# A change to a kernel

A Trainium2 kernel in raw Bass. Each change is traced through the code before it is run; then its result is given, and at the end why.

## The inputs

From the reference program:

~~~python
D_MODEL = 1024
BATCH = 1
SEQ = 1024
DEPTH = 1
POOL_WIDTH = D_MODEL // 2
POOL_WINDOWS = (2, 4, 8, 16)
POOL_GROUP = POOL_WIDTH // len(POOL_WINDOWS)
LRU_WIDTH = D_MODEL - POOL_WIDTH
LRU_HEADS = 8
LRU_HEAD_DIM = LRU_WIDTH // LRU_HEADS
CONV_WIDTH = 4
LRU_C = 8.0
MIX_WIDTH = POOL_WIDTH + LRU_WIDTH
IN_WIDTH = POOL_WIDTH + 2 * LRU_WIDTH
D_FF = ((8 * D_MODEL // 3 + 255) // 256) * 256
EPS = 1e-6
kernel_name = "hymba_pool_rglru_block"
_drawn_inputs = setup_inputs
def setup_inputs(seed: int = 0) -> dict:
    key = jax.random.key(seed)
    ks = jax.random.split(key, 24)
    f32 = jnp.float32
    def nrm(k, shape, fan_in):
        return jax.random.normal(k, shape, f32) * (fan_in ** -0.5)
    def gain(k, shape):
        return 1.0 + 0.05 * jax.random.normal(k, shape, f32)
    x = jax.random.normal(ks[0], (BATCH, SEQ, D_MODEL), f32)
    ln1_g = gain(ks[1], (DEPTH, D_MODEL))
    w_in = nrm(ks[2], (DEPTH, D_MODEL, IN_WIDTH), D_MODEL)
    pool_w = nrm(ks[3], (DEPTH, len(POOL_WINDOWS), POOL_GROUP, POOL_GROUP), POOL_GROUP)
    pool_scale = 1.0 + 0.1 * jax.random.normal(ks[4], (DEPTH, POOL_WIDTH), f32)
    conv_w = nrm(ks[5], (DEPTH, CONV_WIDTH, LRU_WIDTH), CONV_WIDTH)
    conv_b = 0.02 * jax.random.normal(ks[6], (DEPTH, LRU_WIDTH), f32)
    w_a = nrm(ks[7], (DEPTH, LRU_HEADS, LRU_HEAD_DIM, LRU_HEAD_DIM), LRU_HEAD_DIM)
    b_a = 0.02 * jax.random.normal(ks[8], (DEPTH, LRU_WIDTH), f32)
    w_i = nrm(ks[9], (DEPTH, LRU_HEADS, LRU_HEAD_DIM, LRU_HEAD_DIM), LRU_HEAD_DIM)
    b_i = 0.02 * jax.random.normal(ks[10], (DEPTH, LRU_WIDTH), f32)
    u = jax.random.uniform(ks[11], (DEPTH, LRU_WIDTH), f32, minval=0.9, maxval=0.999)
    s = u ** (1.0 / LRU_C)
    lam = jnp.log(s) - jnp.log1p(-s)
    gn_pool_g = gain(ks[12], (DEPTH, POOL_WIDTH))
    gn_lru_g = gain(ks[13], (DEPTH, LRU_WIDTH))
    w_out = nrm(ks[14], (DEPTH, MIX_WIDTH, D_MODEL), MIX_WIDTH)
    ln2_g = gain(ks[15], (DEPTH, D_MODEL))
    w_ffn_gate = nrm(ks[16], (DEPTH, D_MODEL, D_FF), D_MODEL)
    w_ffn_up = nrm(ks[17], (DEPTH, D_MODEL, D_FF), D_MODEL)
    w_ffn_down = nrm(ks[18], (DEPTH, D_FF, D_MODEL), D_FF)
    lnf_g = gain(ks[19], (D_MODEL,))
    return {"x": x, "ln1_g": ln1_g, "w_in": w_in, "pool_w": pool_w, "pool_scale": pool_scale,
            "conv_w": conv_w, "conv_b": conv_b, "w_a": w_a, "b_a": b_a, "w_i": w_i, "b_i": b_i,
            "lam": lam, "gn_pool_g": gn_pool_g, "gn_lru_g": gn_lru_g, "w_out": w_out,
            "ln2_g": ln2_g, "w_ffn_gate": w_ffn_gate, "w_ffn_up": w_ffn_up,
            "w_ffn_down": w_ffn_down, "lnf_g": lnf_g}
def setup_inputs(seed=0):
    import zlib
    import numpy as np
    out = dict(_drawn_inputs(seed))
    spreads = {}
    factors = {'b_a': 21.86, 'b_i': 8.0}
    for name, (base, spread) in spreads.items():
        noise = np.random.default_rng([zlib.crc32(name.encode()), seed]).standard_normal(out[name].shape)
        drawn = base * np.exp(spread * noise) if base else spread * noise
        out[name] = __import__('jax').numpy.asarray(drawn.astype(out[name].dtype))
    for name, factor in factors.items():
        out[name] = (out[name] * factor).astype(out[name].dtype)
    return out
~~~

## The kernel

This version passes the check below. Parts that the changes do not touch are left out, as marked.

~~~python
from contextlib import ExitStack
import concourse.bass as bass
from concourse import mybir
F32 = mybir.dt.float32
F32R = mybir.dt.float32r
ALU = mybir.AluOpType
ACT = mybir.ActivationFunctionType
P = 128
KIB = 1024
def hymba_pool_rglru_block(nc, x, ln1_g, w_in, pool_w, pool_scale, conv_w, conv_b, w_a, b_a, w_i, b_i,
                           lam, gn_pool_g, gn_lru_g, w_out, ln2_g, w_gate, w_up, w_down, lnf_g, out):
    S, D = x.shape[1], x.shape[2]
    HALF = S // 2
    TT = S // P
    KT = D // P
    GW = pool_w.shape[1] * pool_w.shape[2]
    GT = GW // P
    TAPS = conv_w.shape[1]
    HD = w_a.shape[2]
    F = w_gate.shape[2]
    FT = F // P
    CH = 2
    NCH = FT // CH
    NH = D // 512
    PAD = 16
    WINDOWS = (2, 4, 8, 16)
    EPS = 1e-6
    LRU_C = 8.0
    COLS = list(range(GT, 2 * GT)) + list(range(GT)) + list(range(2 * GT, 3 * GT))
    NC_IN = len(COLS)
    POOL0, GATE0 = GT, 2 * GT
# ... lines 32 to 38 left out
    with ExitStack() as ctx:
        BASE = (nc.sbuf_base + 255) // 256 * 256
        ctx.enter_context(nc.sbuf_tensor("arena", [P, 207 * 256], F32))
        def at(name, kib, shape, dt=F32):
            return nc.alloc_sbuf_tensor_at(name, shape, dt, offset=BASE + int(kib * KIB))
# ... lines 44 to 50 left out
        sumA = at("sumA", 128, [P, PAD + S])
# ... lines 52 to 84 left out
        tmp = at("tmp", 204.5, [P, 3 * TT])
        gvar = at("gvar", 204.75, [P, 2 * TT])
        gsd = at("gsd", 205, [P, 2 * TT])
        grstd = at("grstd", 205.25, [P, 2 * TT])
# ... lines 89 to 91 left out
        psum = [ctx.enter_context(nc.psum_tensor(f"bank{b}", [P, 512], F32)) for b in range(8)]
        pj, pg, pt = psum[0:4], psum[4:6], psum[6:8]
        def sem(name):
            return ctx.enter_context(nc.semaphore(name))
        x_in = [sem(f"x_in{t}") for t in range(TT)]
# ... lines 97 to 108 left out
        sd_ok = sem("sd_ok")
# ... lines 110 to 113 left out
        u_ok = sem("u_ok")
# ... lines 115 to 125 left out
        var_ok = sem("var_ok")
# ... lines 127 to 142 left out
        proj_ok = sem("proj_ok")
        gates_ok = sem("gates_ok")
        poolmm_ok = sem("poolmm_ok")
        ss_ok = sem("ss_ok")
# ... lines 147 to 154 left out
        NROWS = row
        def v(name, j):
            return vec[:, VEC[name] + j:VEC[name] + j + 1]
        def f32(ap):
            return ap.bitcast(F32)
        def cols(c):
            return slice(c * P, (c + 1) * P)
        def half(i):
            return slice(i * HALF, (i + 1) * HALF)
        def padded(i):
            return slice(PAD + i * HALF, PAD + (i + 1) * HALF)
# ... lines 166 to 168 left out
        ys_lo = [w_lo[0][:, GT * s:GT * (s + 1), :] for s in range(2)]
        t2 = t2b[:]
        down_bank = [*pg, *pt]
        NCONST = 2 + 4 + PAD
        block = ctx.enter_context(nc.Block())
        @block.sync
        def _(sp_q):
            def load_w_in(c):
                if c >= 2:
                    sp_q.wait_ge(w_hi_ok, c - 1)
                    sp_q.wait_ge(w_lo_ok, c - 1)
                sp_q.dma_start(w_raw[:, c % 2], w_in_v[:, :, cols(COLS[c])]).then_inc(w_in_slot[c % 2], 16)
            def load_x(t):
                sp_q.dma_start(h[:, t, :], xf[cols(t), :]).then_inc(x_in[t], 16)
            load_x(0)
            load_x(1)
            sp_q.dma_start(g_row[:], ln1_g.to_broadcast([P, D])).then_inc(grow_in, 16)
            load_x(2)
            load_x(3)
            load_w_in(0)
            for name, src in (("conv_w", conv_w[0].rearrange("t (j p) -> (t j) p", p=P)),
                              ("conv_b", conv_b.rearrange("o (j p) -> (o j) p", p=P)),
                              ("b_a", b_a.rearrange("o (j p) -> (o j) p", p=P)),
                              ("b_i", b_i.rearrange("o (j p) -> (o j) p", p=P)),
                              ("lam", lam.rearrange("o (j p) -> (o j) p", p=P)),
                              ("pool_scale", pool_scale.rearrange("o (j p) -> (o j) p", p=P)),
                              ("gn_pool", gn_pool_g.rearrange("o (j p) -> (o j) p", p=P)),
                              ("gn_lru", gn_lru_g.rearrange("o (j p) -> (o j) p", p=P))):
                sp_q.dma_start(vrows[VEC[name]:VEC[name] + src.shape[0], :], src).then_inc(rows_in, 16)
            for t in range(4, TT):
                load_x(t)
            load_w_in(1)
            sp_q.wait_ge(zeroed, 2)
            for wt, dst in ((w_a, gate_w[0]), (w_i, gate_w[1])):
                blocks = wt[0].rearrange("(j b) c d -> b c j d", b=P // HD)
                for b in range(P // HD):
                    s = slice(b * HD, (b + 1) * HD)
                    sp_q.dma_start(dst[s, :, s], blocks[b]).then_inc(small_in, 16)
            sp_q.dma_start(pool_ws[:], pool_w[0].rearrange("g c d -> c g d")).then_inc(small_in, 16)
            for c in range(2, NC_IN):
                load_w_in(c)
            for q in range(4):
                if q == 0:
                    sp_q.wait_ge(w_hi_ok, NC_IN)
                    sp_q.wait_ge(w_lo_ok, NC_IN)
                else:
                    sp_q.wait_ge(wo_hi_ok, q)
# ... lines 216 to 220 left out
            def load_gu(i, s):
                col = (i * CH + s) * P
                sp_q.dma_start(gu_raw[s][:, 0], w_gate_v[:, :, bass.ds(col, P)]).then_inc(gu_in[s], 16)
                sp_q.dma_start(gu_raw[s][:, 1], w_up_v[:, :, bass.ds(col, P)]).then_inc(gu_in[s], 16)
            def load_dn(i):
                sp_q.dma_start(dn_raw[:], w_down_v[:, bass.ds(i * CH, CH), :]).then_inc(dn_in, 16)
# ... lines 227 to 248 left out
        def _(pool):
            steps = 0
            def step(ins):
                nonlocal steps
                steps += 1
                ins.then_inc(zeroed, 1)
                pool.wait_ge(zeroed, steps)
# ... lines 256 to 261 left out
            for b in (*ub, sumA, sumB):
                pool.memset(b[:, 0:PAD], 0.0).then_inc(consts, 1)
            for t in range(PAD):
                pool.memset(invp[:, t:t + 1], 1.0 / (t + 1)).then_inc(consts, 1)
            def split_w(c):
                pool.wait_ge(w_hi_ok, c + 1)
                pool.tensor_tensor(w_lo[c % 2][:], w_raw[:, c % 2], f32(w_hi[c % 2][:]), ALU.subtract)\
                    .then_inc(w_lo_ok, 1)
            split_w(0)
            split_w(1)
            for c in range(NC_IN):
                j = c - 2
                if 0 <= j < GT:
                    pool.wait_ge(gate_evac, 4 * j + 4)
                    pool.tensor_tensor(ig[:], ig[:], xc[j % 2][:], ALU.mult).then_inc(ix_ok, 1)
                p = c - POOL0 - 2
                if 1 <= p < GT:
                    pool.wait_ge(psq_ok, 2 * p + 2)
                    if p >= 2:
                        pool.wait_ge(ssum_ok, p - 1)
                    pool.tensor_tensor(ssum[0][:], ssum[0][:], rg[:], ALU.add).then_inc(ssum_ok, 1)
                if c + 2 < NC_IN:
                    split_w(c + 2)
            def add_lru_squares(g):
                pool.wait_ge(lsq_ok, g + 1)
                if g >= 2:
                    pool.wait_ge(ssum_ok, GT - 1 + g - 1)
                pool.tensor_tensor(ssum[1][:], ssum[1][:], rg[:], ALU.add).then_inc(ssum_ok, 1)
            for g in range(1, GT - 1):
                add_lru_squares(g)
            for n in range(4 * TT):
                pool.wait_ge(ys_hi_ok, n + 1)
                pool.tensor_tensor(ys_lo[n % 2], y[n // (2 * TT)][:, :, cols(n % TT)], f32(ys_hi[n % 2]),
                                   ALU.subtract).then_inc(ys_lo_ok, 1)
                if n == 1:
                    add_lru_squares(GT - 1)
            def split_gu(n, s):
                pool.wait_ge(gu_hi_ok, n + 1)
                pool.tensor_tensor(gu_lo[s][:], gu_raw[s][:], f32(gu_hi[s][:]), ALU.subtract).then_inc(gu_lo_ok, 1)
            def split_dn(i):
                pool.wait_ge(dn_hi_ok, i + 1)
                pool.tensor_tensor(dn_lo[:], dn_raw[:], f32(dn_hi[:]), ALU.subtract).then_inc(dn_lo_ok, 1)
# ... lines 304 to 311 left out
        def _(act):
            def split_w(c):
                act.wait_ge(w_in_slot[c % 2], 16 * (c // 2 + 1))
                if c >= 2:
                    act.wait_ge(proj_ok, 2 * (c - 1))
                act.copy(w_hi[c % 2][:], w_raw[:, c % 2]).then_inc(w_hi_ok, 1)
            def nT_hi_part(n):
                for b in range(2):
                    act.wait_ge(xT_ok, 2 * n + b + 1)
                    act.copy(nT_hi[:, 4 * b:4 * b + 4, cols(n % TT)],
                             pt[b][:].rearrange("p (k n) -> p k n", k=4)).then_inc(n_hi_ok, 1)
            def squares(n, t, scratch):
                if n > 0:
                    act.wait_ge(sq_ok, n)
                act.activation(scratch, h[:, t, :], ACT.Square, accum_out=ssq[:, n:n + 1]).then_inc(sq_ok, 1)
            def norm_sqrt(n, lo, hi):
                act.wait_ge(var_ok, n)
                act.activation(sd[:, lo:hi], var[:, lo:hi], ACT.Sqrt).then_inc(sd_ok, 1)
            for t in range(4):
                act.wait_ge(x_in[t], 16)
                squares(t, t, sumA[:, PAD:])
            norm_sqrt(1, 0, 4)
            split_w(0)
            for t in range(4):
                nT_hi_part(t)
            for t in range(4, TT):
                act.wait_ge(x_in[t], 16)
                squares(t, t, sumA[:, PAD:])
            norm_sqrt(2, 4, TT)
            act.wait_ge(vT_ok, 1)
            act.copy(vec[:, 0:NROWS], pg[0][:, 0:NROWS]).then_inc(vec_ok, 1)
            for t in range(4, TT):
                nT_hi_part(t)
            split_w(1)
            act.wait_ge(abs_ok, 1)
            act.activation(sp[:, 1], sp[:, 0], ACT.Exp, scale=-1.0).then_inc(exp_ok, 1)
            def evacuate(c, i):
                u = 2 * c + i
                act.wait_ge(proj_ok, u + 1)
                if i == 0 and c >= 2:
                    if c < POOL0 + 2:
                        act.wait_ge(xc_ok, c - 1)
                    elif c < GATE0 + 2:
                        act.wait_ge(d_ok, c - 1 - POOL0)
                    else:
                        act.wait_ge(lmul_ok, c - 1 - GATE0)
                if c < POOL0:
                    if i == 0 and c == 0:
                        act.wait_ge(xT_ok, 2 * TT)
                        act.wait_ge(vec_ok, 1)
                    if i == 0 and c >= 2:
                        act.wait_ge(gates_ok, 4 * (c - 1))
                        act.wait_ge(ix_ok, c - 1)
                    act.copy(ub[c % 2][:, padded(i)], pj[u % 4][:])
                    act.activation(xc[c % 2][:, half(i)], pj[u % 4][:], ACT.Identity,
                                   bias=v("conv_b", c), scale=v("conv_w", (TAPS - 1) * GT + c)).then_inc(u_ok, 1)
                elif c < GATE0:
                    act.copy(ub[c % 2][:, padded(i)], pj[u % 4][:]).then_inc(u_ok, 1)
                else:
                    act.activation(ub[c % 2][:, padded(i)], pj[u % 4][:], ACT.Gelu_apprx_tanh).then_inc(u_ok, 1)
            def sigmoids(j, i):
                for g, (dst, bias) in enumerate(((rg, "b_a"), (ig, "b_i"))):
                    n = 4 * j + 2 * i + g
                    act.wait_ge(gates_ok, n + 1)
                    if i == 0 and g == 0 and j > 0:
                        act.wait_ge(scan_ok, j)
                    act.activation(dst[:, half(i)], pg[n % 2][:], ACT.Sigmoid, bias=v(bias, j)).then_inc(gate_evac, 1)
            def decay(j):
                act.wait_ge(gate_evac, 4 * j + 4)
                if j == 0:
                    act.wait_ge(decay_ok, 2)
                act.activation(t2, rg[:], ACT.Tanh, scale=sp[:, 6, j:j + 1]).then_inc(t2_ok, 1)
                act.activation(ag[:], rg[:], ACT.Exp, scale=sp[:, 7, j:j + 1]).then_inc(a_ok, 1)
            def root(j):
                act.wait_ge(clamp_ok, j + 1)
                act.activation(t2, t2, ACT.Sqrt).then_inc(sqrt_ok, 1)
            def pool_squares(p):
                for i in range(2):
                    w = 2 * p + i
                    act.wait_ge(poolmm_ok, w + 1)
                    if w == 0:
                        act.wait_ge(scan_ok, GT)
                    if p >= 2 and i == 0:
                        act.wait_ge(ssum_ok, p - 1)
                    dst = ssum[0] if p == 0 else rg
                    act.activation(dst[:, half(i)], pg[w % 2][:], ACT.Square, scale=v("pool_scale", p))\
                        .then_inc(psq_ok, 1)
            def lru_squares(g):
                act.wait_ge(lmul_ok, g + 1)
                if g >= 1:
                    act.wait_ge(ssum_ok, GT - 1 + g - 1)
                dst = ssum[1] if g == 0 else rg
                act.activation(dst[:], y[1][:, g, :], ACT.Square).then_inc(lsq_ok, 1)
            def split_wo(q):
                act.wait_ge(wo_in, 16 * (q + 1))
                if q == 0:
                    act.wait_ge(poolmm_ok, 2 * GT)
                elif q == 1:
                    act.wait_ge(ss_ok, 2)
                else:
                    act.wait_ge(op_ok, TT * (q - 1))
                act.copy(wo_hi[q % 2][:], wo_raw).then_inc(wo_hi_ok, 1)
            for c in range(NC_IN):
                if 0 <= c - 2 < GT:
                    sigmoids(c - 2, 1)
                    decay(c - 2)
                evacuate(c, 0)
                if 0 <= c - 2 < GT:
                    root(c - 2)
                if 0 <= c - POOL0 - 2 < GT:
                    pool_squares(c - POOL0 - 2)
                evacuate(c, 1)
                if c + 2 < NC_IN:
                    split_w(c + 2)
                if 0 <= c - 1 < GT:
                    sigmoids(c - 1, 0)
                if c - 1 >= GATE0:
                    lru_squares(c - 1 - GATE0)
                if c == NC_IN - 2:
                    split_wo(0)
            def group_sqrt(g):
                act.wait_ge(var_ok, 2 + g + 1)
                act.activation(gsd[:, g * TT:(g + 1) * TT], gvar[:, g * TT:(g + 1) * TT], ACT.Sqrt).then_inc(sd_ok, 1)
            def y_hi_part(n):
                if n == 0:
                    act.wait_ge(proj_ok, 2 * (NC_IN - 1))
                    act.wait_ge(pool_y, 2 * GT)
                if n == 2 * TT:
                    act.wait_ge(lru_y, GT)
                if n >= 2:
                    act.wait_ge(op_ok, n - 1)
                act.copy(ys_hi[n % 2], y[n // (2 * TT)][:, :, cols(n % TT)]).then_inc(ys_hi_ok, 1)
            def split_gu(i, s):
                act.wait_ge(gu_in[s], (i + 1) * 32)
                if isinstance(i, int) and i == 0:
                    act.wait_ge(op_ok, TT * (3 + s))
                else:
                    act.wait_ge(gu_ok, (i - 1) * (2 * CH) + (2 * s + 2))
                act.copy(gu_hi[s][:], gu_raw[s][:]).then_inc(gu_hi_ok, 1)
            for n in range(3 * TT + 1):
                y_hi_part(n)
                if n == 0:
                    group_sqrt(0)
                    lru_squares(GT - 1)
                if n == 5:
                    group_sqrt(1)
                    split_wo(1)
                if n == TT + 1:
                    split_wo(2)
                if n == 2 * TT + 1:
                    split_wo(3)
            for m in range(TT + 4):
                if m < TT - 1:
                    y_hi_part(3 * TT + m + 1)
                if m == 1:
                    split_gu(0, 0)
                if 1 <= m <= TT:
                    act.wait_ge(op_evac, 3 * TT + m)
                    squares(TT + m - 1, m - 1, ub[0][:, PAD:])
                    norm_sqrt(4 + m, TT + m - 1, TT + m)
                if m == TT + 1:
                    split_gu(0, 1)
                if m >= 4:
                    nT_hi_part(TT + m - 4)
            def swiglu(i, s, hh):
                g = i * (2 * CH) + (2 * s + hh)
                act.wait_ge(gu_ok, g + 1)
                if not (isinstance(i, int) and i == 0 and s == 0):
                    act.wait_ge(hf_ok, g - 1)
                act.activation(silu[hh][:], pj[2 * hh][:], ACT.Silu).then_inc(silu_ok, 1)
                act.wait_ge(hf_ok, g + 1)
                act.copy(hT_hi[:, s, half(hh)], hf[hh][:]).then_inc(hT_hi_ok, 1)
# ... lines 484 to 500 left out
            for m in range(TT):
                act.wait_ge(d_evac, NH * (TT * (NCH - 1) + m + 1))
                squares(2 * TT + m, m, fin_sq[:])
                norm_sqrt(4 + TT + m + 1, 2 * TT + m, 2 * TT + m + 1)
        @block.vector
        def _(dve):
            steps = 0
            def step(ins):
                nonlocal steps
                steps += 1
                ins.then_inc(dve_step, 1)
                dve.wait_ge(dve_step, steps)
            def rsqrt(var_, sd_, out_, tmp_):
                step(dve.reciprocal(out_, sd_))
                step(dve.tensor_tensor(tmp_, out_, out_, ALU.mult))
                step(dve.tensor_tensor(tmp_, tmp_, var_, ALU.mult))
                step(dve.tensor_scalar(tmp_, tmp_, -0.5, 1.5, ALU.mult, ALU.add))
                step(dve.tensor_tensor(out_, out_, tmp_, ALU.mult))
            def variance(lo, hi):
                dve.wait_ge(sq_ok, hi)
                dve.tensor_scalar(var[:, lo:hi], ssq[:, lo:hi], 1.0 / D, EPS, ALU.mult, ALU.add).then_inc(var_ok, 1)
            def norm_rsqrt(n, lo, hi):
                dve.wait_ge(sd_ok, n)
                rsqrt(var[:, lo:hi], sd[:, lo:hi], rstd[:, lo:hi], tmp[:, lo:hi])
            def normalise(n, xs):
                if n % TT >= 2:
                    dve.wait_ge(xT_ok, 2 * (n - 1))
                if n == 0:
                    dve.wait_ge(grow_in, 16)
                if n == TT:
                    dve.wait_ge(grow_in, 32)
                    dve.wait_ge(proj_ok, 2 * NC_IN)
                dve.scalar_tensor_tensor(out=xs[n % 2][:], in0=h[:, n % TT, :], scalar=rstd[:, n:n + 1],
                                         in1=g_row[:], op0=ALU.mult, op1=ALU.mult).then_inc(xs_ok, 1)
            def nT_lo_part(n):
                for b in range(2):
                    dve.wait_ge(n_hi_ok, 2 * n + b + 1)
                    dst = (slice(None), slice(4 * b, 4 * b + 4), cols(n % TT))
                    dve.tensor_tensor(nT_lo[dst], pt[b][:].rearrange("p (k n) -> p k n", k=4), f32(nT_hi[dst]),
                                      ALU.subtract).then_inc(n_lo_ok, 1)
            for b in range(2):
                variance(4 * b, 4 * b + 4)
                norm_rsqrt(b + 1, 4 * b, 4 * b + 4)
                for t in range(4 * b, 4 * b + 4):
                    normalise(t, xc)
                    if t > 4 * b:
                        nT_lo_part(t - 1)
                nT_lo_part(4 * b + 3)
            dve.wait_ge(vec_ok, 1)
            L = vec[:, VEC["lam"]:VEC["lam"] + GT]
            dve.scalar_tensor_tensor(out=sp[:, 0], in0=L, scalar=-1.0, in1=L, op0=ALU.mult, op1=ALU.max)\
                .then_inc(abs_ok, 1)
            dve.wait_ge(exp_ok, 1)
# ... lines 554 to 559 left out
            for k in range(17, 1, -2):
                step(dve.scalar_tensor_tensor(out=acc, in0=acc, scalar=1.0 / k, in1=s2, op0=ALU.add, op1=ALU.mult))
            step(dve.scalar_tensor_tensor(out=acc, in0=acc, scalar=1.0, in1=s1, op0=ALU.add, op1=ALU.mult))
            step(dve.tensor_scalar(pos, L, -1.0, 0.0, ALU.mult, ALU.max))
            step(dve.scalar_tensor_tensor(out=acc, in0=acc, scalar=2.0, in1=pos, op0=ALU.mult, op1=ALU.add))
            dve.tensor_scalar(sp[:, 6], acc, LRU_C / 2, None, ALU.mult).then_inc(decay_ok, 1)
            dve.tensor_scalar(sp[:, 7], acc, -LRU_C, None, ALU.mult).then_inc(decay_ok, 1)
            def convolve(j):
                dve.wait_ge(u_ok, 2 * j + 2)
                for k in range(TAPS - 1):
                    off = PAD - (TAPS - 1) + k
                    ins = dve.scalar_tensor_tensor(out=xc[j % 2][:], in0=ub[j % 2][:, off:off + S],
                                                   scalar=v("conv_w", k * GT + j), in1=xc[j % 2][:],
                                                   op0=ALU.mult, op1=ALU.add)
                    if k < TAPS - 2:
                        step(ins)
                ins.then_inc(xc_ok, 1)
            def recur(j):
                dve.wait_ge(t2_ok, j + 1)
                dve.tensor_scalar(t2, t2, 0.0, None, ALU.max).then_inc(clamp_ok, 1)
                dve.wait_ge(sqrt_ok, j + 1)
                dve.wait_ge(a_ok, j + 1)
                step(dve.scalar_tensor_tensor(out=t2, in0=ag[:], scalar=1.0, in1=t2, op0=ALU.add, op1=ALU.mult))
                dve.wait_ge(ix_ok, j + 1)
                step(dve.tensor_tensor(ig[:], ig[:], t2, ALU.mult))
                dve.tensor_tensor_scan(y[1][:, j, :], ag[:], ig[:], 0.0, ALU.mult, ALU.add).then_inc(scan_ok, 1)
            def window_mean(p):
                w, src = WINDOWS[p], ub[p % 2]
                dve.wait_ge(u_ok, 2 * (POOL0 + p) + 2)
                cur, nxt, other = src, sumA, sumB
                for k in range(p + 1):
                    lag = 1 << k
                    step(dve.tensor_tensor(nxt[:, PAD:], cur[:, PAD:], cur[:, PAD - lag:PAD - lag + S], ALU.add))
                    cur, nxt, other = nxt, other, nxt
                if p >= 2:
                    dve.wait_ge(poolmm_ok, 2 * (p - 1))
                d = xc[p % 2]
                step(dve.scalar_tensor_tensor(out=d[:], in0=cur[:, PAD:], scalar=1.0 / w, in1=src[:, PAD:],
                                              op0=ALU.mult, op1=ALU.subtract))
                step(dve.scalar_tensor_tensor(out=dfix[:], in0=invp[:], scalar=1.0 / w, in1=cur[:, PAD:2 * PAD],
                                              op0=ALU.max, op1=ALU.mult))
                dve.tensor_tensor(d[:, 0:PAD], dfix[:], src[:, PAD:2 * PAD], ALU.subtract).then_inc(d_ok, 1)
            def pool_output(p):
                for i in range(2):
                    w = 2 * p + i
                    dve.wait_ge(psq_ok, w + 1)
                    dve.tensor_scalar(y[0][:, p, half(i)], pg[w % 2][:], v("pool_scale", p), v("gn_pool", p),
                                      ALU.mult, ALU.mult).then_inc(pool_y, 1)
            def gate_lru(g):
                c = GATE0 + g
                dve.wait_ge(u_ok, 2 * c + 2)
                dve.tensor_tensor(y[1][:, g, :], y[1][:, g, :], ub[c % 2][:, PAD:], ALU.mult).then_inc(lmul_ok, 1)
            def lru_gain(g):
                dve.wait_ge(lsq_ok, g + 1)
                dve.tensor_scalar(y[1][:, g, :], y[1][:, g, :], v("gn_lru", g), None, ALU.mult).then_inc(lru_y, 1)
            def split_wo(q):
                dve.wait_ge(wo_hi_ok, q + 1)
                dve.tensor_tensor(wo_lo[q % 2][:], wo_raw, f32(wo_hi[q % 2][:]), ALU.subtract).then_inc(wo_lo_ok, 1)
            dve.wait_ge(consts, NCONST)
            for c in range(NC_IN):
                if 0 <= c - 2 < GT:
                    recur(c - 2)
                if 0 <= c - POOL0 - 2 < GT:
                    pool_output(c - POOL0 - 2)
                if c < POOL0:
                    convolve(c)
                elif c < GATE0:
                    window_mean(c - POOL0)
                else:
                    gate_lru(c - GATE0)
                    if c > GATE0:
                        lru_gain(c - GATE0 - 1)
                if c == NC_IN - 2:
                    split_wo(0)
            def group_variance(g):
                dve.wait_ge(ss_ok, g + 1)
                dve.tensor_scalar(gvar[:, g * TT:(g + 1) * TT], pt[g][:, 0:TT], 1.0 / GW, EPS, ALU.mult, ALU.add)\
                    .then_inc(var_ok, 1)
            def group_rsqrt(g):
                dve.wait_ge(sd_ok, 2 + g + 1)
                t = slice(g * TT, (g + 1) * TT)
                rsqrt(gvar[:, t], gsd[:, t], grstd[:, t], tmp[:, 0:TT])
            def add_projection(n):
                m, ch, g = n % TT, (n // TT) % 2, n // (2 * TT)
                dst = h[:, m, ch * 512:(ch + 1) * 512]
                dve.wait_ge(op_ok, n + 1)
                dve.scalar_tensor_tensor(out=dst, in0=pj[n % 4][:], scalar=grstd[:, g * TT + m:g * TT + m + 1],
                                         in1=dst, op0=ALU.mult, op1=ALU.add).then_inc(op_evac, 1)
            group_variance(0)
            group_rsqrt(0)
            for n in range(3 * TT):
                if n == 1:
                    lru_gain(GT - 1)
# ... lines 653 to 657 left out
                if n == TT:
                    split_wo(2)
                if n == 2 * TT:
                    split_wo(3)
            for m in range(TT + 4):
                if m < TT:
                    add_projection(3 * TT + m)
                if 1 <= m <= TT:
                    variance(TT + m - 1, TT + m)
                if 2 <= m <= TT + 1:
                    norm_rsqrt(4 + m - 1, TT + m - 2, TT + m - 1)
                    normalise(TT + m - 2, xs2)
                if m >= 4:
                    nT_lo_part(TT + m - 4)
            def swiglu(i, s, hh):
                g = i * (2 * CH) + (2 * s + hh)
                dve.wait_ge(silu_ok, g + 1)
                if not (isinstance(i, int) and i == 0 and s == 0):
                    dve.wait_ge(hT_hi_ok, g - 1)
                dve.tensor_tensor(hf[hh][:], silu[hh][:], pj[2 * hh + 1][:], ALU.mult).then_inc(hf_ok, 1)
                dve.wait_ge(hT_hi_ok, g + 1)
                dve.tensor_tensor(hT_lo[:, s, half(hh)], hf[hh][:], f32(hT_hi[:, s, half(hh)]), ALU.subtract)\
                    .then_inc(hT_lo_ok, 1)
            def add_down(i, m):
                for ch in range(NH):
                    d = NH * m + ch
                    dst = h[:, m, ch * 512:(ch + 1) * 512]
                    dve.wait_ge(down_ok, i * (NH * TT) + (d + 1))
                    dve.tensor_tensor(dst, down_bank[d % 4][:], dst, ALU.add).then_inc(d_evac, 1)
            def chunk(i):
                for s in range(CH):
                    for hh in range(2):
                        swiglu(i, s, hh)
# ... lines 691 to 698 left out
            for m in range(TT + 2):
                if m < TT:
                    add_down(NCH - 1, m)
                if 1 <= m <= TT:
                    variance(2 * TT + m - 1, 2 * TT + m)
                if m >= 2:
                    n = 2 * TT + m - 2
                    norm_rsqrt(4 + TT + m - 1, n, n + 1)
                    if m == 2:
                        dve.wait_ge(grow_in, 48)
                    dve.scalar_tensor_tensor(out=fin[m - 2][:], in0=h[:, m - 2, :], scalar=rstd[:, n:n + 1],
                                             in1=g_row[:], op0=ALU.mult, op1=ALU.mult).then_inc(fin_ok, 1)
        @block.tensor
        def _(pe):
            def three_pass(bank, pairs):
                n = len(pairs)
                for k, (s_hi, s_lo, m_hi, m_lo) in enumerate(pairs):
                    pe.matmul(bank, s_lo, m_hi, start=(k == 0), stop=False)
                    pe.matmul(bank, s_hi, m_lo, start=False, stop=False)
                    ins = pe.matmul(bank, s_hi, m_hi, start=False, stop=(k == n - 1))
                return ins
            def transposes(n, xs):
                pe.wait_ge(xs_ok, n + 1)
                for b in range(2):
                    if n == TT:
                        pe.wait_ge(var_ok, 4)
                    if n > 0:
                        pe.wait_ge(n_lo_ok, 2 * (n - 1) + b + 1)
                    for k in range(4):
                        ins = pe.transpose(pt[b][:, cols(k)], xs[n % 2][:, cols(4 * b + k)], ident[:])
                    ins.then_inc(xT_ok, 1)
            def project(c, i):
                u = 2 * c + i
                if i == 0:
                    pe.wait_ge(w_lo_ok, c + 1)
                if c == 0:
                    pe.wait_ge(n_lo_ok, TT * (i + 1))
                if u >= 4:
                    pe.wait_ge(u_ok, u - 3)
                s = c % 2
                three_pass(pj[u % 4][:], [(w_hi[s][:, k], w_lo[s][:, k], nT_hi[:, k, half(i)], nT_lo[:, k, half(i)])
                                          for k in range(KT)]).then_inc(proj_ok, 1)
            def gates(j, i):
                if i == 0:
                    pe.wait_ge(xc_ok, j + 1)
                for g in range(2):
                    n = 4 * j + 2 * i + g
                    if n >= 2:
                        pe.wait_ge(gate_evac, n - 1)
                    if n == 0:
                        pe.wait_ge(vec_ok, 1)
                        pe.wait_ge(small_in, 16 * 5)
                    pe.matmul(pg[n % 2][:], gate_w[g][:, j], xc[j % 2][:, half(i)], start=True, stop=True)\
                        .then_inc(gates_ok, 1)
            def pool_product(p):
                pe.wait_ge(d_ok, p + 1)
                for i in range(2):
                    w = 2 * p + i
                    if p == 0:
                        pe.wait_ge(gate_evac, 4 * GT - 1 + i)
                    else:
                        pe.wait_ge(pool_y, w - 1)
                    pe.matmul(pg[w % 2][:], pool_ws[:, p], xc[p % 2][:, half(i)], start=True, stop=True)\
                        .then_inc(poolmm_ok, 1)
            def group_sums(g):
                pe.wait_ge(ssum_ok, (GT - 1) * (g + 1))
                for m in range(TT):
                    ins = pe.matmul(pt[g][:, m:m + 1], ssum[g][:, cols(m)], ones[:, 0:1], start=True, stop=True)
                ins.then_inc(ss_ok, 1)
            def project_out(n):
                q, s = n // TT, n % 2
                pe.wait_ge(ys_lo_ok, n + 1)
                if n % TT == 0:
                    pe.wait_ge(wo_lo_ok, q + 1)
                if n < 4:
                    pe.wait_ge(u_ok, 2 * NC_IN - 3 + n)
                else:
                    pe.wait_ge(op_evac, n - 3)
                three_pass(pj[n % 4][:], [(ys_hi[s][:, k], ys_lo[s][:, k], wo_hi[q % 2][:, k], wo_lo[q % 2][:, k])
                                          for k in range(GT)]).then_inc(op_ok, 1)
# ... lines 779 to 781 left out
            for t in range(4):
                transposes(t, xc)
            project(0, 0)
            for t in range(4, TT):
                transposes(t, xc)
            project(0, 1)
            for c in range(1, NC_IN):
                project(c, 0)
                if 0 <= c - 2 < GT:
                    gates(c - 2, 1)
                if 0 <= c - POOL0 - 2 < GT:
                    pool_product(c - POOL0 - 2)
                if c == NC_IN - 1:
                    group_sums(0)
# ... lines 796 to 804 left out
            def gate_or_up(i, s, hh, w):
                return three_pass(pj[2 * hh + w][:], [(gu_hi[s][:, w, k], gu_lo[s][:, w, k], nT_hi[:, k, half(hh)],
                                                       nT_lo[:, k, half(hh)]) for k in range(KT)])
# ... lines 808 to 845 left out
_INS = ["x", "ln1_g", "w_in", "pool_w", "pool_scale", "conv_w", "conv_b", "w_a", "b_a", "w_i", "b_i", "lam",
        "gn_pool_g", "gn_lru_g", "w_out", "ln2_g", "w_ffn_gate", "w_ffn_up", "w_ffn_down", "lnf_g"]
def kernel(**inputs):
# ... lines 849 to 853 left out
    for name in _INS:
        a = np.ascontiguousarray(inputs[name])
        arrays[f"in_{name}"] = a
        args.append(nc.dram_tensor(f"in_{name}", a.shape, mybir.dt.from_np(a.dtype), kind="ExternalInput").ap())
    shape = inputs["x"].shape
    args.append(nc.dram_tensor("out_dram", shape, F32, kind="ExternalOutput").ap())
# ... lines 860 to 863 left out
~~~

## The check

Each version is built for the chip and then run in the instruction-level simulator with its race detector on. The run must end, and the outputs must be finite and agree with the reference within bounds. A version can fail by a data race, a semaphore race, a deadlock, NaN or inf, wrong values, a read of memory that it has not written, or a refusal by the build. The simulator fills memory that was never written with NaN and refuses most reads of bytes that still belong to an earlier tile.

## Change 1, to the kernel above

~~~diff
--- before.py
+++ after.py
@@ -169,6 +169,13 @@
         ys_lo = [w_lo[0][:, GT * s:GT * (s + 1), :] for s in range(2)]
         t2 = t2b[:]
         down_bank = [*pg, *pt]
+        BATCHES = ((0, 2), (2, 4), (4, TT))
+        NB = len(BATCHES)
+        UNITS = [(0, 0), (1, 0), (0, 1), (1, 1)] + [(c, i) for c in range(2, NC_IN) for i in range(2)]
+        def position(c, i):
+            return UNITS.index((c, i))
+        def after(c):
+            return max(position(c, 0), position(c, 1)) + 1
         NCONST = 2 + 4 + PAD
         block = ctx.enter_context(nc.Block())
         @block.sync
@@ -186,6 +193,9 @@
             load_x(2)
             load_x(3)
             load_w_in(0)
+            load_w_in(1)
+            for t in range(4, TT):
+                load_x(t)
             for name, src in (("conv_w", conv_w[0].rearrange("t (j p) -> (t j) p", p=P)),
                               ("conv_b", conv_b.rearrange("o (j p) -> (o j) p", p=P)),
                               ("b_a", b_a.rearrange("o (j p) -> (o j) p", p=P)),
@@ -195,9 +205,6 @@
                               ("gn_pool", gn_pool_g.rearrange("o (j p) -> (o j) p", p=P)),
                               ("gn_lru", gn_lru_g.rearrange("o (j p) -> (o j) p", p=P))):
                 sp_q.dma_start(vrows[VEC[name]:VEC[name] + src.shape[0], :], src).then_inc(rows_in, 16)
-            for t in range(4, TT):
-                load_x(t)
-            load_w_in(1)
             sp_q.wait_ge(zeroed, 2)
             for wt, dst in ((w_a, gate_w[0]), (w_i, gate_w[1])):
                 blocks = wt[0].rearrange("(j b) c d -> b c j d", b=P // HD)
@@ -287,14 +294,15 @@
                 if g >= 2:
                     pool.wait_ge(ssum_ok, GT - 1 + g - 1)
                 pool.tensor_tensor(ssum[1][:], ssum[1][:], rg[:], ALU.add).then_inc(ssum_ok, 1)
-            for g in range(1, GT - 1):
-                add_lru_squares(g)
+            add_lru_squares(1)
             for n in range(4 * TT):
                 pool.wait_ge(ys_hi_ok, n + 1)
                 pool.tensor_tensor(ys_lo[n % 2], y[n // (2 * TT)][:, :, cols(n % TT)], f32(ys_hi[n % 2]),
                                    ALU.subtract).then_inc(ys_lo_ok, 1)
                 if n == 1:
-                    add_lru_squares(GT - 1)
+                    add_lru_squares(2)
+                if n == 2:
+                    add_lru_squares(3)
             def split_gu(n, s):
                 pool.wait_ge(gu_hi_ok, n + 1)
                 pool.tensor_tensor(gu_lo[s][:], gu_raw[s][:], f32(gu_hi[s][:]), ALU.subtract).then_inc(gu_lo_ok, 1)
@@ -313,7 +321,7 @@
             def split_w(c):
                 act.wait_ge(w_in_slot[c % 2], 16 * (c // 2 + 1))
                 if c >= 2:
-                    act.wait_ge(proj_ok, 2 * (c - 1))
+                    act.wait_ge(proj_ok, after(c - 2))
                 act.copy(w_hi[c % 2][:], w_raw[:, c % 2]).then_inc(w_hi_ok, 1)
             def nT_hi_part(n):
                 for b in range(2):
@@ -327,26 +335,30 @@
             def norm_sqrt(n, lo, hi):
                 act.wait_ge(var_ok, n)
                 act.activation(sd[:, lo:hi], var[:, lo:hi], ACT.Sqrt).then_inc(sd_ok, 1)
-            for t in range(4):
-                act.wait_ge(x_in[t], 16)
-                squares(t, t, sumA[:, PAD:])
-            norm_sqrt(1, 0, 4)
+            def batch_squares(b):
+                for t in range(*BATCHES[b]):
+                    act.wait_ge(x_in[t], 16)
+                    squares(t, t, sumA[:, PAD:])
+            batch_squares(0)
+            norm_sqrt(1, *BATCHES[0])
+            batch_squares(1)
+            nT_hi_part(0)
+            nT_hi_part(1)
+            norm_sqrt(2, *BATCHES[1])
             split_w(0)
-            for t in range(4):
-                nT_hi_part(t)
-            for t in range(4, TT):
-                act.wait_ge(x_in[t], 16)
-                squares(t, t, sumA[:, PAD:])
-            norm_sqrt(2, 4, TT)
+            nT_hi_part(2)
+            nT_hi_part(3)
+            split_w(1)
+            batch_squares(2)
+            norm_sqrt(3, *BATCHES[2])
             act.wait_ge(vT_ok, 1)
             act.copy(vec[:, 0:NROWS], pg[0][:, 0:NROWS]).then_inc(vec_ok, 1)
             for t in range(4, TT):
                 nT_hi_part(t)
-            split_w(1)
             act.wait_ge(abs_ok, 1)
             act.activation(sp[:, 1], sp[:, 0], ACT.Exp, scale=-1.0).then_inc(exp_ok, 1)
             def evacuate(c, i):
-                u = 2 * c + i
+                u = position(c, i)
                 act.wait_ge(proj_ok, u + 1)
                 if i == 0 and c >= 2:
                     if c < POOL0 + 2:
@@ -411,26 +423,8 @@
                 else:
                     act.wait_ge(op_ok, TT * (q - 1))
                 act.copy(wo_hi[q % 2][:], wo_raw).then_inc(wo_hi_ok, 1)
-            for c in range(NC_IN):
-                if 0 <= c - 2 < GT:
-                    sigmoids(c - 2, 1)
-                    decay(c - 2)
-                evacuate(c, 0)
-                if 0 <= c - 2 < GT:
-                    root(c - 2)
-                if 0 <= c - POOL0 - 2 < GT:
-                    pool_squares(c - POOL0 - 2)
-                evacuate(c, 1)
-                if c + 2 < NC_IN:
-                    split_w(c + 2)
-                if 0 <= c - 1 < GT:
-                    sigmoids(c - 1, 0)
-                if c - 1 >= GATE0:
-                    lru_squares(c - 1 - GATE0)
-                if c == NC_IN - 2:
-                    split_wo(0)
             def group_sqrt(g):
-                act.wait_ge(var_ok, 2 + g + 1)
+                act.wait_ge(var_ok, NB + g + 1)
                 act.activation(gsd[:, g * TT:(g + 1) * TT], gvar[:, g * TT:(g + 1) * TT], ACT.Sqrt).then_inc(sd_ok, 1)
             def y_hi_part(n):
                 if n == 0:
@@ -441,6 +435,33 @@
                 if n >= 2:
                     act.wait_ge(op_ok, n - 1)
                 act.copy(ys_hi[n % 2], y[n // (2 * TT)][:, :, cols(n % TT)]).then_inc(ys_hi_ok, 1)
+            for c, i in UNITS[0:4]:
+                evacuate(c, i)
+            split_w(2)
+            split_w(3)
+            sigmoids(0, 0)
+            for c in range(2, NC_IN):
+                if 0 <= c - 2 < GT:
+                    sigmoids(c - 2, 1)
+                    decay(c - 2)
+                evacuate(c, 0)
+                if 0 <= c - 2 < GT:
+                    root(c - 2)
+                if 0 <= c - POOL0 - 2 < GT:
+                    pool_squares(c - POOL0 - 2)
+                if c == NC_IN - 1:
+                    y_hi_part(0)
+                    y_hi_part(1)
+                    group_sqrt(0)
+                evacuate(c, 1)
+                if c + 2 < NC_IN:
+                    split_w(c + 2)
+                if 0 <= c - 1 < GT:
+                    sigmoids(c - 1, 0)
+                if c - 1 >= GATE0:
+                    lru_squares(c - 1 - GATE0)
+                if c == NC_IN - 2:
+                    split_wo(0)
             def split_gu(i, s):
                 act.wait_ge(gu_in[s], (i + 1) * 32)
                 if isinstance(i, int) and i == 0:
@@ -448,11 +469,9 @@
                 else:
                     act.wait_ge(gu_ok, (i - 1) * (2 * CH) + (2 * s + 2))
                 act.copy(gu_hi[s][:], gu_raw[s][:]).then_inc(gu_hi_ok, 1)
-            for n in range(3 * TT + 1):
+            lru_squares(GT - 1)
+            for n in range(2, 3 * TT + 1):
                 y_hi_part(n)
-                if n == 0:
-                    group_sqrt(0)
-                    lru_squares(GT - 1)
                 if n == 5:
                     group_sqrt(1)
                     split_wo(1)
@@ -461,6 +480,8 @@
                 if n == 2 * TT + 1:
                     split_wo(3)
             for m in range(TT + 4):
+                if m >= 4:
+                    nT_hi_part(TT + m - 4)
                 if m < TT - 1:
                     y_hi_part(3 * TT + m + 1)
                 if m == 1:
@@ -468,11 +489,9 @@
                 if 1 <= m <= TT:
                     act.wait_ge(op_evac, 3 * TT + m)
                     squares(TT + m - 1, m - 1, ub[0][:, PAD:])
-                    norm_sqrt(4 + m, TT + m - 1, TT + m)
+                    norm_sqrt(NB + 2 + m, TT + m - 1, TT + m)
                 if m == TT + 1:
                     split_gu(0, 1)
-                if m >= 4:
-                    nT_hi_part(TT + m - 4)
             def swiglu(i, s, hh):
                 g = i * (2 * CH) + (2 * s + hh)
                 act.wait_ge(gu_ok, g + 1)
@@ -501,7 +520,7 @@
             for m in range(TT):
                 act.wait_ge(d_evac, NH * (TT * (NCH - 1) + m + 1))
                 squares(2 * TT + m, m, fin_sq[:])
-                norm_sqrt(4 + TT + m + 1, 2 * TT + m, 2 * TT + m + 1)
+                norm_sqrt(NB + 2 + TT + m + 1, 2 * TT + m, 2 * TT + m + 1)
         @block.vector
         def _(dve):
             steps = 0
@@ -538,14 +557,14 @@
                     dst = (slice(None), slice(4 * b, 4 * b + 4), cols(n % TT))
                     dve.tensor_tensor(nT_lo[dst], pt[b][:].rearrange("p (k n) -> p k n", k=4), f32(nT_hi[dst]),
                                       ALU.subtract).then_inc(n_lo_ok, 1)
-            for b in range(2):
-                variance(4 * b, 4 * b + 4)
-                norm_rsqrt(b + 1, 4 * b, 4 * b + 4)
-                for t in range(4 * b, 4 * b + 4):
+            for b, (lo, hi) in enumerate(BATCHES):
+                variance(lo, hi)
+                norm_rsqrt(b + 1, lo, hi)
+                for t in range(lo, hi):
                     normalise(t, xc)
-                    if t > 4 * b:
+                    if t > lo:
                         nT_lo_part(t - 1)
-                nT_lo_part(4 * b + 3)
+                nT_lo_part(hi - 1)
             dve.wait_ge(vec_ok, 1)
             L = vec[:, VEC["lam"]:VEC["lam"] + GT]
             dve.scalar_tensor_tensor(out=sp[:, 0], in0=L, scalar=-1.0, in1=L, op0=ALU.mult, op1=ALU.max)\
@@ -565,7 +584,7 @@
             dve.tensor_scalar(sp[:, 6], acc, LRU_C / 2, None, ALU.mult).then_inc(decay_ok, 1)
             dve.tensor_scalar(sp[:, 7], acc, -LRU_C, None, ALU.mult).then_inc(decay_ok, 1)
             def convolve(j):
-                dve.wait_ge(u_ok, 2 * j + 2)
+                dve.wait_ge(u_ok, after(j))
                 for k in range(TAPS - 1):
                     off = PAD - (TAPS - 1) + k
                     ins = dve.scalar_tensor_tensor(out=xc[j % 2][:], in0=ub[j % 2][:, off:off + S],
@@ -585,7 +604,7 @@
                 dve.tensor_tensor_scan(y[1][:, j, :], ag[:], ig[:], 0.0, ALU.mult, ALU.add).then_inc(scan_ok, 1)
             def window_mean(p):
                 w, src = WINDOWS[p], ub[p % 2]
-                dve.wait_ge(u_ok, 2 * (POOL0 + p) + 2)
+                dve.wait_ge(u_ok, after(POOL0 + p))
                 cur, nxt, other = src, sumA, sumB
                 for k in range(p + 1):
                     lag = 1 << k
@@ -607,7 +626,7 @@
                                       ALU.mult, ALU.mult).then_inc(pool_y, 1)
             def gate_lru(g):
                 c = GATE0 + g
-                dve.wait_ge(u_ok, 2 * c + 2)
+                dve.wait_ge(u_ok, after(c))
                 dve.tensor_tensor(y[1][:, g, :], y[1][:, g, :], ub[c % 2][:, PAD:], ALU.mult).then_inc(lmul_ok, 1)
             def lru_gain(g):
                 dve.wait_ge(lsq_ok, g + 1)
@@ -615,6 +634,14 @@
             def split_wo(q):
                 dve.wait_ge(wo_hi_ok, q + 1)
                 dve.tensor_tensor(wo_lo[q % 2][:], wo_raw, f32(wo_hi[q % 2][:]), ALU.subtract).then_inc(wo_lo_ok, 1)
+            def group_variance(g):
+                dve.wait_ge(ss_ok, g + 1)
+                dve.tensor_scalar(gvar[:, g * TT:(g + 1) * TT], pt[g][:, 0:TT], 1.0 / GW, EPS, ALU.mult, ALU.add)\
+                    .then_inc(var_ok, 1)
+            def group_rsqrt(g):
+                dve.wait_ge(sd_ok, NB + g + 1)
+                t = slice(g * TT, (g + 1) * TT)
+                rsqrt(gvar[:, t], gsd[:, t], grstd[:, t], tmp[:, 0:TT])
             dve.wait_ge(consts, NCONST)
             for c in range(NC_IN):
                 if 0 <= c - 2 < GT:
@@ -626,27 +653,20 @@
                 elif c < GATE0:
                     window_mean(c - POOL0)
                 else:
+                    if c == NC_IN - 1:
+                        group_variance(0)
+                        group_rsqrt(0)
                     gate_lru(c - GATE0)
                     if c > GATE0:
                         lru_gain(c - GATE0 - 1)
                 if c == NC_IN - 2:
                     split_wo(0)
-            def group_variance(g):
-                dve.wait_ge(ss_ok, g + 1)
-                dve.tensor_scalar(gvar[:, g * TT:(g + 1) * TT], pt[g][:, 0:TT], 1.0 / GW, EPS, ALU.mult, ALU.add)\
-                    .then_inc(var_ok, 1)
-            def group_rsqrt(g):
-                dve.wait_ge(sd_ok, 2 + g + 1)
-                t = slice(g * TT, (g + 1) * TT)
-                rsqrt(gvar[:, t], gsd[:, t], grstd[:, t], tmp[:, 0:TT])
             def add_projection(n):
                 m, ch, g = n % TT, (n // TT) % 2, n // (2 * TT)
                 dst = h[:, m, ch * 512:(ch + 1) * 512]
                 dve.wait_ge(op_ok, n + 1)
                 dve.scalar_tensor_tensor(out=dst, in0=pj[n % 4][:], scalar=grstd[:, g * TT + m:g * TT + m + 1],
                                          in1=dst, op0=ALU.mult, op1=ALU.add).then_inc(op_evac, 1)
-            group_variance(0)
-            group_rsqrt(0)
             for n in range(3 * TT):
                 if n == 1:
                     lru_gain(GT - 1)
@@ -660,15 +680,15 @@
                 if n == 2 * TT:
                     split_wo(3)
             for m in range(TT + 4):
+                if m >= 4:
+                    nT_lo_part(TT + m - 4)
                 if m < TT:
                     add_projection(3 * TT + m)
                 if 1 <= m <= TT:
                     variance(TT + m - 1, TT + m)
                 if 2 <= m <= TT + 1:
-                    norm_rsqrt(4 + m - 1, TT + m - 2, TT + m - 1)
+                    norm_rsqrt(NB + 2 + m - 1, TT + m - 2, TT + m - 1)
                     normalise(TT + m - 2, xs2)
-                if m >= 4:
-                    nT_lo_part(TT + m - 4)
             def swiglu(i, s, hh):
                 g = i * (2 * CH) + (2 * s + hh)
                 dve.wait_ge(silu_ok, g + 1)
@@ -703,7 +723,7 @@
                     variance(2 * TT + m - 1, 2 * TT + m)
                 if m >= 2:
                     n = 2 * TT + m - 2
-                    norm_rsqrt(4 + TT + m - 1, n, n + 1)
+                    norm_rsqrt(NB + 2 + TT + m - 1, n, n + 1)
                     if m == 2:
                         dve.wait_ge(grow_in, 48)
                     dve.scalar_tensor_tensor(out=fin[m - 2][:], in0=h[:, m - 2, :], scalar=rstd[:, n:n + 1],
@@ -721,17 +741,17 @@
                 pe.wait_ge(xs_ok, n + 1)
                 for b in range(2):
                     if n == TT:
-                        pe.wait_ge(var_ok, 4)
+                        pe.wait_ge(var_ok, NB + 2)
                     if n > 0:
                         pe.wait_ge(n_lo_ok, 2 * (n - 1) + b + 1)
                     for k in range(4):
                         ins = pe.transpose(pt[b][:, cols(k)], xs[n % 2][:, cols(4 * b + k)], ident[:])
                     ins.then_inc(xT_ok, 1)
             def project(c, i):
-                u = 2 * c + i
+                u = position(c, i)
                 if i == 0:
                     pe.wait_ge(w_lo_ok, c + 1)
-                if c == 0:
+                if c <= 1:
                     pe.wait_ge(n_lo_ok, TT * (i + 1))
                 if u >= 4:
                     pe.wait_ge(u_ok, u - 3)
@@ -782,10 +802,13 @@
             for t in range(4):
                 transposes(t, xc)
             project(0, 0)
+            project(1, 0)
             for t in range(4, TT):
                 transposes(t, xc)
             project(0, 1)
-            for c in range(1, NC_IN):
+            project(1, 1)
+            gates(0, 0)
+            for c in range(2, NC_IN):
                 project(c, 0)
                 if 0 <= c - 2 < GT:
                     gates(c - 2, 1)
~~~

### Trace

1. The hunks, in order.
 - Setup: `BATCHES` = (0,2),(2,4),(4,8), `NB` = 3, `UNITS`, `position` and `after`.
 - sync: `load_w_in(1)` and x tiles 4 to 7 move ahead of the `vrows` loads.
 - pool: `add_lru_squares` 2 and 3 move after `ys_lo` n=1 and n=2.
 - act start: `split_w` waits on `after(c - 2)`; three norm batches; `split_w(1)` moves earlier; `evacuate` uses `position`.
 - act main: units 0 to 3 are peeled; `y_hi_part(0)`, `y_hi_part(1)` and `group_sqrt(0)` move inside c=11; the late `nT_hi_part` moves first in its m trip; `var_ok` counts use `NB`.
 - dve: three batches; `u_ok` waits use `after`; group 0 statistics move into c=11; the late `nT_lo_part` moves first; `sd_ok` counts use `NB`.
 - pe: `project(1,0)` comes before transposes 4 to 7, then `project(0,1)`, `project(1,1)`, `gates(0,0)`, and the loop starts at c=2.

2. Constants: TT=8, GT=4, NC_IN=12, POOL0=4, GATE0=8. Positions are (0,0)=0, (1,0)=1, (0,1)=2, (1,1)=3, and 2c+i from c=2. `after(0)`=3, `after(1)`=4, `after(2)`=6, `after(11)`=24. PE and act both run units in this order, so `pj[u % 4]`, `proj_ok` u+1 and `u_ok` u-3 match. `project(2,0)` is u=4 and waits for `u_ok` 1, the evacuation of pj[0].

3. Start-up, batch 0. Act runs squares 0 and 1, and dve `variance(0, 2)` waits for `sq_ok` 2 and raises `var_ok` to 1. Act's `norm_sqrt(1)` raises `sd_ok` to 1. Dve normalises 0 and 1, then `nT_lo_part(0)` needs `n_hi_ok` 2. Act runs squares 2 and 3, then nT_hi 0 and 1. PE transposes(1) needs `n_lo_ok` 1 and 2, which come from `nT_lo_part(0)`. Could `norm_sqrt(2)` block this? Its `var_ok` 2 follows `nT_lo_part(1)`, which needs `n_hi_ok` 4, already issued. No cycle exists.

4. Batches 1 and 2. `normalise(2)` waits for `xT_ok` 2 and `normalise(3)` for 4. Act runs nT_hi 2 and 3 after `split_w(0)`, which needs only its DMA. Then `split_w(1)` precedes squares 4 to 7, so PE's `project(1,0)` gets `w_lo_ok` 2 without waiting on later act work. `normalise(4)` waits for `xT_ok` 6 and `normalise(5)` for 8, both from transposes before the projections. `nT_hi_part(4)` waits for `xT_ok` 9 from transposes(4), after `project(1,0)`. The chain advances. The transpose of `vrows` is in left-out lines; its DMAs have no wait in front, so their move cannot block.

5. Does `project(1,*)` read unfinished nT? `if c <= 1: pe.wait_ge(n_lo_ok, TT * (i + 1))` gives 8 for tiles 0 to 3 and 16 for all. Each nT_lo follows its nT_hi through `n_hi_ok`. Closed by that line.

6. `evacuate(1,0)` now writes xc[1] and ub[1] before `evacuate(0,1)`. xc[1] was the source of transposes(7). `evacuate(0,0)`, earlier on act, waits for `xT_ok` 16 and `vec_ok` 1. `convolve(0)` waits for `u_ok` 3, covering positions 0 and 2; `convolve(1)` waits for 4. A fixed wait of 2 would have been short, but `after(j)` covers it.

7. Weights. `split_w(2)` overwrites w_hi[0] and waits for `proj_ok` 3, whose last unit is (0,1). `split_w(3)` waits for 4. Pool's w_lo writes wait for `w_hi_ok` c+1 behind that. `load_w_in(2)` waits for `w_hi_ok` 1 and `w_lo_ok` 1. The earlier `split_w(1)` writes w_hi[1], whose address is in a left-out line; no printed overlap with `vrows` exists.

8. Gates. The peeled `gates(0,0)` waits for `xc_ok` 1 and overwrites pg[0] after `vec_ok`. Act's `sigmoids(0,0)` follows `split_w(3)`, which needs only `proj_ok` 4 and DMA. PE c=2 runs `project(2,0)` with `w_lo_ok` 3, then `gates(0,1)` with `gate_evac` 1 and 2. Act c=2 runs `sigmoids(0,1)`, `decay(0)`, then evacuation with `gates_ok` 4 and `ix_ok` 1; pool c=2 supplies ix after `gate_evac` 4. The tail of PE's loop is partly left out (lines 796 to 804).

9. c=11. PE: `project(11,0)`, then `group_sums(0)` on `ssum_ok` 3 from pool c=9. Act: `evacuate(11,0)`, then `y_hi_part(0)` on `proj_ok` 22 and `pool_y` 8. Unit 22 leaves only c=11 outstanding, which uses slot 1, and `ys_lo` lies in w_lo[0]. Could group 0 deadlock? Dve `group_variance(0)` waits for `ss_ok` 1, act `group_sqrt(0)` for `var_ok` 4, dve `group_rsqrt(0)` for `sd_ok` 4. None needs `evacuate(11,1)` or `gate_lru(3)`. `evacuate(11,0)` needs `lmul_ok` 2 from dve c=9. The chain terminates.

10. LRU squares. Pool `add_lru_squares(1)` needs `lsq_ok` 2 from act c=10. Pool n=0 and n=1 need `ys_hi_ok` 1 and 2, issued in c=11. `add_lru_squares(2)` needs `lsq_ok` 3 from the end of c=11. `lru_squares(3)` waits for `ssum_ok` 5, this add, before overwriting rg. Act's `y_hi_part(2)` waits for `op_ok` 1; `project_out(0)` needs `ys_lo_ok` 1, `wo_lo_ok` 1 and `u_ok` 21. Pool n=2 then leads to add 3 and `ssum_ok` 6. `group_sums(1)` on PE is left out. It would block if placed before `project_out(0)`; act's use at n=5, after `op_ok` 4, makes a later placement plausible.

11. Counters. `var_ok`: 3 batches plus 2 groups make 5, and the first late variance makes 6. `norm_sqrt(NB + 2 + 1)` waits for 6. Dve at m=2 waits for `sd_ok` 6. The final phase starts at 14 on both sides: act m=0 gives 5+8+1, dve m=2 gives 5+8+2-1. PE's `pe.wait_ge(var_ok, NB + 2)` is 5, after both pt banks were read.

12. Late reorder at m=4. Act waits for `xT_ok` 17 before `y_hi_part(29)`, and dve runs `nT_lo_part(8)` before `add_projection(28)`. Transposes(8) needs `xs_ok` 9 from dve m=2. Act m=3 has issued y_hi 28, and dve m=3 has run `add_projection(27)`, so PE can reach `project_out(28)`. A cycle requires PE to place transposes(8) after `project_out(29)`; that loop is left out. `normalise(10)` needs `xT_ok` 18 and so transposes(8), and `normalise(11)` needs 20, consistent with a one-tile step. At m=8, `squares` needs `op_evac` 32 from dve m=7. No printed line closes a cycle.

13. Weighing. Every printed count was moved consistently and buffer reuse stays guarded. The riskiest new access is `evacuate(1,0)` writing xc[1], closed by `act.wait_ge(xT_ok, 2 * TT)`. The residual risk is a deadlock from PE's left-out placement of `group_sums(1)` or transposes(8). The forecast is a pass.

Verdict before the run: it passes the check (chance of passing: 85 in 100).

### Result

The version passed the check.

## Why change 1 passed

A near version deadlocked:

~~~text
DeadlockException: Deadlock detected!
simulate(): machine quiescent with 54 timeline(s) still parked — deadlock:
  core 0 I-1011: parked on SemWait { wait: SyncWait { sync_type: semaphore, id: 127, ant_name: Some("n_hi_ok"), wait_mode: sem_ge_imm, wait_value: Some(1), wait_reg: None }, receive_overhead_ns: 7 }
  core 0 I-147: parked on SemWait { wait: SyncWait { sync_type: semaphore, id: 128, ant_name: Some("w_hi_ok"), wait_mode: sem_ge_imm, wait_value: Some(1), wait_reg: None }, receive_overhead_ns: 0 }
[cut]
~~~

From that version to this one:

~~~diff
--- before.py
+++ after.py
@@ -336,18 +336,20 @@
                 act.wait_ge(var_ok, n)
                 act.activation(sd[:, lo:hi], var[:, lo:hi], ACT.Sqrt).then_inc(sd_ok, 1)
-            def batch(b):
+            def batch_squares(b):
                 for t in range(*BATCHES[b]):
                     act.wait_ge(x_in[t], 16)
                     squares(t, t, sumA[:, PAD:])
-                norm_sqrt(b + 1, *BATCHES[b])
-            batch(0)
-            batch(1)
+            batch_squares(0)
+            norm_sqrt(1, *BATCHES[0])
+            batch_squares(1)
             nT_hi_part(0)
             nT_hi_part(1)
+            norm_sqrt(2, *BATCHES[1])
             split_w(0)
             nT_hi_part(2)
             nT_hi_part(3)
             split_w(1)
-            batch(2)
+            batch_squares(2)
+            norm_sqrt(3, *BATCHES[2])
             act.wait_ge(vT_ok, 1)
             act.copy(vec[:, 0:NROWS], pg[0][:, 0:NROWS]).then_inc(vec_ok, 1)
~~~

The weakest place is act's start-up order. With `BATCHES = ((0, 2), (2, 4), (4, TT))`, dve finishes batch 0 before it runs `variance(2, 4)`. Finishing it includes `nT_lo_part(0)` and `nT_lo_part(1)`, which wait for `n_hi_ok` 1 to 4. Those increments come only from act's `nT_hi_part(0)` and `nT_hi_part(1)`. Act's second square root waits for `var_ok` 2. It must therefore stand after them, as the passing version has it: `nT_hi_part(1)`, then `norm_sqrt(2, *BATCHES[1])`. The squares of tiles 2 and 3 need only `x_in` and `sq_ok`, so they may stay in front.

The near version kept `norm_sqrt(b + 1, *BATCHES[b])` inside `batch(b)`, so `batch(1)` put the wait for `var_ok` 2 ahead of `nT_hi_part(0)`. Act then waited for dve, and dve waited for act. The message shows `n_hi_ok` with `wait_value: Some(1)`, likely the first wait in `nT_lo_part(0)`. It also shows `w_hi_ok` with value 1, likely pool's `split_w(0)` or sync's `load_w_in(2)`, starved because act's `split_w(0)` stood behind the blocked square root. Act's own park is not in the visible part of the message. The rule comes from the code: each engine block issues its waits in program order.

On a chip. No chip run of this version is shown, and a pass in the simulator leaves that open.

The trace in hindsight. The forecast was right. Step 3 decided it: it asked whether `norm_sqrt(2)` could block and closed this with the `n_hi_ok` 4 increments already issued, which is exactly the order the near version lacked. Step 13 named `evacuate(1,0)` as the riskiest access. That closure holds, but the demonstrated failure lay at step 3's place. Steps 7, 8, 10 and 12 rested partly on left-out lines: the address of w_hi[1], the tail of PE's loop, and the placement of `group_sums(1)` and transposes(8). The pass settles the deadlock doubts of steps 10 and 12 for the simulated run.

To carry over. When a start-up loop is cut into smaller batches across engines, check for each later batch's wait on work that the other engine reaches only after finishing the earlier batch: everything the other engine needs to finish the earlier batch must be issued ahead of that wait on the waiting engine.
